# A change to a kernel

A Trainium2 kernel in Tile. Each change is traced through the code before it is run; then its result is given, and at the end why.

## The inputs

From the reference program:

~~~python
D_MODEL = 2048
BATCH = 1
SEQ = 256
DEPTH = 2
DEC_BATCH = 8
DEC_SEQ = 8
PAST_LEN = 2048
PAGE_SIZE = 128
A_HEADS = 8
A_HEAD_DIM = D_MODEL // 16
A_WIDTH = A_HEADS * A_HEAD_DIM
MOBA_BLOCK = 256
MOBA_TOPK = 3
MOBA_Q_CHUNK = 32
REL_BUCKETS = 32
REL_MAX_DIST = 128
B_HEADS = 4
B_HEAD_DIM = D_MODEL // 8
B_WIDTH = B_HEADS * B_HEAD_DIM
MLSTM_CHUNK = 64
C_WIDTH = D_MODEL
CONV_K = 3
N_EVEN = (DEPTH + 1) // 2
N_ODD = DEPTH // 2
EVEN_SPLITS = (A_WIDTH,) * 4 + (B_WIDTH,) * 5 + (B_HEADS, B_HEADS)
EVEN_IN = sum(EVEN_SPLITS)
EVEN_MIX = A_WIDTH + B_WIDTH
ODD_IN = 4 * C_WIDTH
ALPHA = (2.0 * DEPTH) ** 0.25
BETA = (8.0 * DEPTH) ** -0.25
LN_EPS = 1e-5
kernel_name = 'moba_mlstm_shortconv_deepnorm_step'
~~~

The reference program's inputs, by name, type and shape:

~~~text
x_prompt: float32 [1, 256, 2048]
x_sample: float32 [8, 8, 2048]
cache_k: float32 [1, 160, 128, 8, 128]
cache_v: float32 [1, 160, 128, 8, 128]
page_table: int32 [8, 16]
state_C: float32 [1, 8, 4, 256, 256]
state_n: float32 [1, 8, 4, 256]
state_m: float32 [1, 8, 4]
state_conv: float32 [1, 8, 2, 2048]
w_in_even: float32 [1, 2048, 9224]
w_out_even: float32 [1, 2048, 2048]
mlstm_gate_bias: float32 [1, 8]
mlstm_norm_g: float32 [1, 1024]
rel_bias: float32 [8, 32]
w_in_odd: float32 [1, 2048, 8192]
w_out_odd: float32 [1, 2048, 2048]
conv_w: float32 [1, 3, 2048]
ln_g: float32 [2, 2048]
ln_b: float32 [2, 2048]
~~~

## The kernel

This version passes the check below. Parts that the changes do not touch are left out, as marked.

~~~python
import math
from contextlib import ExitStack
import concourse.bass as bass
import concourse.tile as tile
from concourse import mybir
from concourse._compat import with_exitstack
F32 = mybir.dt.float32
F32R = mybir.dt.float32r
I32 = mybir.dt.int32
AF = mybir.ActivationFunctionType
OP = mybir.AluOpType
AX = mybir.AxisListType
# ... lines 13 to 15 left out
T = 256
NB = 8
NS = 8
N = T + NB * NS
KT = D // 128
AH = 8
BH = 4
DK = 256
NPG = 16
NPOOL = 160
NEG = -1e30
ALPHA = (2.0 * 2) ** 0.25
EPS = 1e-5
SCALE = 128 ** -0.5
EVEN_TILES = 73
N_TILES = EVEN_TILES + 16 + 64 + 16
C_ID, C_CM, C_SM, C_LT, C_OB, C_END = 0, 128, 256, 320, 384, 392
S_LG, S_LB, S_NG, S_CW, S_GB, S_M0, S_REL, S_HIST, S_END = 0, 32, 64, 72, 120, 122, 130, 138, 394
HOLD = "hold"
# ... lines 35 to 38 left out
BETWEEN = 4
SLACK = 0.1
LATE = 3.5
def _rev(ap, first, n):
    return bass.AP(tensor=ap.tensor, offset=ap.offset + first, ap=[list(ap.ap[0]), [-1, n]])
def _free(ap, off, dims):
    return bass.AP(tensor=ap.tensor, offset=ap.offset + off, ap=[list(ap.ap[0])] + [list(d) for d in dims])
class Plan:
    def __init__(self):
        self.pe = self.act = self.dve = self.dma = self.t = 0.0
    def spend(self, engine, cost):
        self.t = max(getattr(self, engine), self.t) + cost
        setattr(self, engine, self.t)
        self.t += 0.1
# ... lines 53 to 58 left out
class Metered:
    def __init__(self, plan, engine, obj, fixed, rate):
        self.__dict__.update(plan=plan, engine=engine, obj=obj, cost=(fixed, rate))
    def __getattr__(self, name):
        return self.plan.metered(self.engine, getattr(self.obj, name), *self.cost)
class Chain:
    def __init__(self, plan):
        self.plan = plan
        self.queue = []
        self.urgent = []
        self.done = set()
        self.names = set()
        self.held = False
        self.t = 0.0
    def add(self, name, gen):
        self.names.add(name)
        self.queue.append((name, gen, self.plan.t))
    def add_urgent(self, name, gen):
        self.urgent.append((name, gen, self.plan.t))
    def step(self, paced=False):
        while self.queue or self.urgent:
# ... lines 80 to 84 left out
            if paced and (t > self.plan.pe + SLACK or self.plan.dve > self.plan.pe + LATE):
                return False
            self.plan.t = t
            try:
                self.held = next(gen) is HOLD
                self.t = self.plan.t
                return True
            except StopIteration:
                self.t = self.plan.t
                self.held = False
                self.done.add(name)
                self.queue.pop(0)
        return False
    def until(self, name):
        while name not in self.done:
            assert self.queue or self.urgent, name
            self.step()
    def flush(self):
        while self.step():
            pass
@with_exitstack
def trunk_kernel(ctx, tc, x_in, kc, vc, pages, cst_in, seg_in, hot_in, small_in, c0_in, n0_in, w_in,
                 y_out, k_out, v_out, cp_out, cs_out, n_out, m_out, conv_out):
    nc = tc.nc
# ... lines 109 to 116 stand in the diff
        plan.spend("pe", 0.11)
        plan.t -= 0.1
        nc.tensor.transpose(out, in_, identity)
    ctx.enter_context(tc.manual_schedule())
    pc = ctx.enter_context(tc.tile_pool(name="pc", bufs=1))
    px = ctx.enter_context(tc.tile_pool(name="px", bufs=1))
    st = ctx.enter_context(tc.tile_pool(name="st", bufs=1))
    ps = ctx.enter_context(tc.tile_pool(name="ps", bufs=1, space=PSUM))
    dr = ctx.enter_context(tc.tile_pool(name="dr", bufs=1, space=DRAM))
    def bank(tag, bufs, shape=(128, 512)):
        return ps.tile(list(shape), F32, name=tag, tag=tag, bufs=bufs)
    lin_bank = lambda: bank("lin", 2)
    kv_bank = lambda: bank("kv", 3)
    a_bank = lambda: bank("mA", 1)
# ... lines 131 to 134 left out
    pt = pc.tile([1, NB * NPG], I32, name="pt")
    eps = pc.tile([128, 1], F32, name="eps")
    ones = pc.tile([128, 128], F32, name="ones")
    ident = cst[:, C_ID:C_ID + 128]
# ... lines 139 to 141 left out
    onb = cst[:, C_OB:C_OB + 8]
    Xh = px.tile([128, KT, N], F32R, name="Xh")
    Xl = px.tile([128, KT, N], F32R, name="Xl")
    M = px.tile([128, KT, N], F32, name="M")
    def split(h, l, src):
        act(h, src, AF.Copy)
        dve.tensor_tensor(l, src, h.bitcast(F32), op=OP.subtract)
    items = []
    podd = {}
    LIN = "lin"
    class Lin:
        def __init__(self, ct, post, tag=LIN, x=None, n=N):
            self.ct, self.post, self.tag, self.x, self.n, self.ps = ct, post, tag, x or even_x, n, None
# ... lines 155 to 161 stand in the diff
            self.split = split
    def lin_load(ct, half):
        def f(raw):
            nc.sync.dma_start(raw, w_in[ct, half])
        return f
    def lin_pe(lt, half):
        def f(hl, between):
            h, l = hl
            if half == 0:
                if f"post{lt.ct - 2}" in C.names:
                    C.until(f"post{lt.ct - 2}")
                lt.ps = lin_bank() if lt.tag == LIN else kv_bank()
            o = lt.ps[:, :lt.n]
            for k in range(8):
                kt = half * 8 + k
                c = slice(k * 128, k * 128 + 128)
                xh, xl = lt.x(kt)
                mm(o, lhsT=h[:, c], rhs=xh, start=kt == 0, stop=False)
                mm(o, lhsT=h[:, c], rhs=xl, start=False, stop=False)
                mm(o, lhsT=l[:, c], rhs=xh, start=False, stop=kt == KT - 1)
                if k == 3:
                    between()
        return f
    def lin_items(lt):
        return [Item(lin_load(lt.ct, half), lin_pe(lt, half), (lambda lt=lt: lt.post(lt.ps[:, :lt.n])) if half else None)
                for half in range(2)]
    def group_items(lts, step):
        out = []
        for half in range(2):
            its = [Item(lin_load(lt.ct, half), None, (lambda lt=lt: lt.post(lt.ps[:, :N])) if half else None)
                   for lt in lts]
            def pe(hls, between, half=half):
                if half == 0:
                    for lt in lts:
                        lt.ps = lin_bank() if lt.tag == LIN else kv_bank()
                for k0 in range(0, 8, step):
                    for lt, (h, l) in zip(lts, hls):
                        for k in range(k0, k0 + step):
                            kt = half * 8 + k
                            c = slice(k * 128, k * 128 + 128)
                            o = lt.ps[:, :N]
                            xh, xl = lt.x(kt)
                            mm(o, lhsT=h[:, c], rhs=xh, start=kt == 0, stop=False)
                            mm(o, lhsT=h[:, c], rhs=xl, start=False, stop=False)
                            mm(o, lhsT=l[:, c], rhs=xh, start=False, stop=kt == KT - 1)
# ... lines 207 to 210 left out
    A, B, C = Chain(plan), Chain(plan), Chain(plan)
    nc.scalar.preload_act_table_set("natural_log_exp_and_others")
    dve.memset(ones, 1.0 / D)
    dve.memset(eps, EPS)
    warm = b_bank()
    for _ in range(13):
        mm(warm[:, :128], lhsT=ones, rhs=ones, start=True, stop=True)
    def x_load(a, b):
        nc.sync.dma_start(M[:, a:b, :], x_in[:, a:b, :])
# ... lines 220 to 231 stand in the diff
    kT = p1_.tile([128, AH, N], F32, name="kT")
    vp = p1_.tile([128, 2, AH, 128], F32, name="vp")
    early = pa_.tile([128, 2048 + 128], F32, name="S", tag="S", bufs=2)
    hot = early[:32, 0:1024]
    rel = dr.tile([8, 512], F32, name="rel")
    def bias_rows():
        r = b_bank()
        mm(r[:8, :512], lhsT=small[:32, S_REL:S_REL + 8], rhs=hot[:, :512], start=True, stop=True)
        yield HOLD
# ... lines 241 to 249 stand in the diff
            act(qT[:, h, :], p[:, :T], AF.Copy)
            dve.tensor_copy(qs[:, h, :], p[:, T:])
        return f
    k_seen = [0]
# ... lines 254 to 261 stand in the diff
    def post_v(h):
        def f(p):
            if h >= 2:
                B.until(f"v{h - 2}")
            v = p1_.tile([128, N], F32, name="vstage", tag="vstage", bufs=2)
            act(v, p, AF.Copy)
            nc.gpsimd.dma_start(v_out[h], v)
            B.add(f"v{h}", v_natural(h, v))
        return f
    def v_natural(h, v):
        yield
        t = b_bank()
        transpose(t[:, 0:128], v[:, 0:128], ident)
        transpose(t[:, 128:256], v[:, 128:256], ident)
        transpose(t[:64, 256:384], v[:, 256:320], ident)
# ... lines 277 to 285 stand in the diff
        act(out, out, AF.Exp, scale=-1.0)
        act(out, out, AF.Ln, bias=1.0)
        yield
        dve.scalar_tensor_tensor(out, p, 0.0, out, op0=OP.min, op1=OP.subtract)
        yield
        act(out if last is None else last, out, AF.Exp)
        yield
    def gate_tile():
        return podd["p"].tile([128, N], F32, name="sg", tag="sg", bufs=2) if podd else pa_.tile([128, N], F32, name="sg", tag="sg")
    def post_ga(h):
        def g(p):
            sg = gate_tile()
            yield from sigmoid(p, sg)
            dve.tensor_tensor(M[:, h, :], p, sg, op=OP.mult)
            B.add(f"attn{h}", prompt_head(h))
        return lambda p: C.add(f"post{cga[h]}", g(p))
    def prompt_head(h):
        bt = p1_.tile([128, 256], F32, name="bt", tag="bt", bufs=2)
        nc.gpsimd.dma_start(bt, bass.AP(tensor=rel.tensor, offset=rel.offset + 512 * h, ap=[[1, 128], [1, 256]]))
        s = b_bank()
        mm(s[:, 0:128], lhsT=qT[:, h, 0:128], rhs=kT[:, h, 0:128], start=True, stop=True)
        mm(s[:, 128:384], lhsT=qT[:, h, 128:256], rhs=kT[:, h, 0:256], start=True, stop=True)
        yield HOLD
        S = p1_.tile([128, 384], F32, name="pS", tag="pS")
        st4 = p1_.tile([128, 8], F32, name="st4", tag="st4", bufs=2)
        dve.scalar_tensor_tensor(S[:, 0:128], s[:, 0:128], SCALE, _rev(bt, 127, 128), op0=OP.mult, op1=OP.add)
        dve.scalar_tensor_tensor(S[:, 128:384], s[:, 128:384], SCALE, _rev(bt, 255, 256), op0=OP.mult, op1=OP.add)
        dve.tensor_reduce(st4[:, 0:1], S[:, 0:128], axis=AX.X, op=OP.max, negate=True)
        dve.tensor_reduce(st4[:, 1:2], S[:, 128:384], axis=AX.X, op=OP.max, negate=True)
        yield
        act(S[:, 0:128], S[:, 0:128], AF.Exp, bias=st4[:, 0:1], accum_out=st4[:, 2:3])
        act(S[:, 128:384], S[:, 128:384], AF.Exp, bias=st4[:, 1:2], accum_out=st4[:, 3:4])
        yield
        dve.reciprocal(st4[:, 4:6], st4[:, 2:4])
        dve.tensor_scalar(S[:, 0:128], S[:, 0:128], st4[:, 4:5], None, op0=OP.mult)
        dve.tensor_scalar(S[:, 128:384], S[:, 128:384], st4[:, 5:6], None, op0=OP.mult)
        yield
        t = b_bank()
        for j in range(3):
            transpose(t[:, j * 128:j * 128 + 128], S[:, j * 128:j * 128 + 128], ident)
        yield HOLD
        P = p1_.tile([128, 384], F32, name="pP", tag="pP")
        act(P, t[:, :384], AF.Copy)
        yield
        o = b_bank()
        mm(o[:, 0:256], lhsT=vp[:, 0, h, :], rhs=P[:, 0:256], start=True, stop=False, skip_group_check=True)
        mm(o[:, 128:256], lhsT=vp[:, 1, h, :], rhs=P[:, 256:384], start=False, stop=True, skip_group_check=True)
# ... lines 333 to 431 stand in the diff
        wi = w.rearrange("p (i j) -> p i j", i=8)
        wi2 = w2.rearrange("p (i j) -> p i j", i=8)
        gj = G[:, None, :].to_broadcast([128, 8, 8])
        gi = G[:, :, None].to_broadcast([128, 8, 8])
        dve.tensor_tensor(wi, gj, gi, op=OP.is_gt)
        dve.tensor_tensor(wi2, gj, gi, op=OP.is_equal)
        dve.tensor_tensor(wi2, wi2, ltri, op=OP.mult)
        dve.tensor_tensor(w, w, w2, op=OP.add)
        dve.tensor_reduce(r[:, 0:8], wi, axis=AX.X, op=OP.add)
        dve.tensor_scalar(r[:, 8:16], r[:, 0:8], 2.5, NEG, op0=OP.is_ge, op1=OP.mult)
        yield
        dve.tensor_reduce(r[:, 16:20], S[:, :1024].rearrange("p (n k) -> p n k", n=4), axis=AX.X, op=OP.max)
        yield
        dve.tensor_reduce(r[:, 20:24], S[:, 1024:2048].rearrange("p (n k) -> p n k", n=4), axis=AX.X, op=OP.max)
        yield
        dve.tensor_reduce(r[:, 24:25], S[:, 2048:2112], axis=AX.X, op=OP.max)
        dve.tensor_tensor(r[:, 16:24], r[:, 16:24], r[:, 8:16], op=OP.add)
        dve.tensor_reduce(r[:, 25:26], r[:, 16:25], axis=AX.X, op=OP.max, negate=True)
        dve.tensor_scalar(r[:, 32:40], r[:, 8:16], r[:, 25:26], None, op0=OP.add)
        yield
        for n in range(8):
            act(S[:, n * 256:n * 256 + 256], S[:, n * 256:n * 256 + 256], AF.Exp, bias=r[:, 32 + n:33 + n],
                accum_out=r[:, 40 + n:41 + n])
            if n % 2:
                yield
# ... lines 457 to 553 stand in the diff
    written = {}
    qm, km = {}, {}
    def open_mlstm():
        B.flush()
        p1.__exit__(None, None, None)
        ml.pool = tc.tile_pool(name="p2", bufs=1)
        ml.p = ml.pool.__enter__()
        ml.ST = ml.p.tile([128, 448], F32, name="dt", tag="dt")[:, 0:N]
        ml.seg = ml.p.tile([128, 3, DK], F32, name="hn", tag="hn").rearrange("p j d -> p (j d)")[0:4, 0:2 * N]
        ml.n0 = ml.p.tile([128, BH, 2, NB], F32, name="n0")
# ... lines 564 to 571 left out
        ml.ks = ml.p.tile([128, DK], F32R, name="kws")
        ml.vs = ml.p.tile([128, 2, DK], F32R, name="vms")
# ... lines 574 to 576 left out
        ml.on = ml.p.tile([128, 8], F32R, name="on")
        act(ml.on, onb, AF.Copy)
# ... lines 579 to 581 left out
    def post_gate(p):
        P2 = ml.p
        g6 = M[:, 10:16, :]
# ... lines 585 to 587 left out
        act(gi, p[0:4], AF.Identity, bias=small[0:4, S_GB:S_GB + 1])
        act(gf, p[32:36], AF.Identity, bias=small[0:4, S_GB + 1:S_GB + 2])
        dve.scalar_tensor_tensor(t, gf, -1.0, gf, op0=OP.mult, op1=OP.max)
        yield
        act(t, t, AF.Exp, scale=-1.0)
        act(t, t, AF.Ln, bias=1.0)
        yield
        dve.scalar_tensor_tensor(lf, gf, 0.0, t, op0=OP.min, op1=OP.subtract)
        dve.tensor_tensor_scan(bb, ml.seg[:, 0:N], lf, 0.0, op0=OP.mult, op1=OP.add)
        a = ml.ST[0:4, :]
        dve.tensor_tensor(a, gi, bb, op=OP.subtract)
# ... lines 599 to 601 left out
        s8 = lambda ap, o: _free(ap, T + o, [[8, 8]])
        dve.tensor_tensor(s8(am, 0), s8(a, 0), m0, op=OP.max)
        dve.tensor_tensor_scan(Mx, ml.seg[:, N:2 * N], am, NEG, op0=OP.add, op1=OP.max)
# ... lines 605 to 695 left out
    def mlstm_head(hd):
# ... lines 697 to 753 left out
        for j, (c, n) in enumerate(TOK):
# ... lines 755 to 761 left out
            else:
                mm(o, lhsT=dt[:64, 384:448], rhs=vn[:64, 2, :257], start=True, stop=False, skip_group_check=True)
                for kt in range(2):
                    mm(t[:64, 256:257], lhsT=ml.qn[:, kt, :], rhs=vn[:, 0, 256:257], start=False, stop=False,
                       skip_group_check=True)
# ... lines 767 to 797 left out
        act(rs, var, AF.Ln, bias=eps)
        act(rs, rs, AF.Exp, scale=-0.5)
# ... lines 800 to 903 left out
        act(y, var, AF.Ln, bias=eps)
        act(y, y, AF.Exp, scale=-0.5)
# ... lines 906 to 919 left out
        its[0].before = fn
# ... lines 921 to 925 left out
    ct = 0
# ... lines 927 to 931 left out
    cq, ck, cv, cga = take(8), take(8), take(8), take(8)
# ... lines 933 to 938 left out
    def first_load(raw):
        begun.append(raw)
        if len(begun) == 3:
            for kind, a, b in START:
                if kind == "x":
                    x_load(a, b)
                else:
                    c = slice(512 * b, 512 * b + 512)
                    nc.sync.dma_start(begun[a][:, c], w_in[cq[a], 0][:, c])
    def first_split(h, l, raw):
        begun.append((h, l, raw))
        if len(begun) == 6:
            for kind, a, b in START:
                if kind == "x":
                    x_split(a, b)
                else:
                    c = slice(512 * b, 512 * b + 512)
                    split(*(t[:, c] for t in begun[3 + a]))
    def load_8(raw, load=lin_load(cq[0], 1)):
        x_load(8, 12)
        load(raw)
    def load_12(raw, load=lin_load(cq[2], 1)):
        load(raw)
        x_load(12, 16)
        for t, src in ((small, small_in), (pt, pages), (hot, hot_in), (cst, cst_in)):
            nc.sync.dma_start(t, src)
    items += group_items(first[:3], 4)
    for it in items[:3]:
        it.load, it.split = first_load, first_split
    items[3].load, items[3].split = load_8, lambda *t: (x_split(8, 12), split(*t))
    items[5].load, items[5].split = load_12, lambda *t: (split(*t), x_split(12, 16))
    for lt in first[3:]:
        items += lin_items(lt)
    lh = []
    for h, c in enumerate(ck):
        lh += lin_items(Lin(c, post_k(h)))
    for h in range(AH):
        lh += lin_items(Lin(cv[h], post_v(h)))
        lh += lin_items(Lin(cga[h], post_ga(h)))
    def first_gate(p):
        open_mlstm()
        C.add(f"post{g_ct}", post_gate(p))
    g_ct = take(1)[0]
    lh += lin_items(Lin(g_ct, first_gate))
    for step in MLSTM_ORDER:
        for n, c in enumerate(take(6 if step[0] == "h" else 4)):
            i = int(step[1])
            if step[0] == "h":
                lh += lin_items(Lin(c, (post_qm, post_km, post_vm)[n // 2](i, n % 2)))
# ... lines 988 to 1000 stand in the diff
    used = 2
    free = len(lh) - TAIL
    head, n_head = HEAD
# ... lines 1004 to 1017 stand in the diff
        items += lh[used:max(goal, used)]
# ... lines 1019 to 1025 stand in the diff
    items[-1].pre = last_half
    def to_out_even():
        for n in (8, 10, 12):
            split_x(n, n + 2)
            C.step()
        C.flush()
        split_x(14, 16)
        ml.pool.__exit__(None, None, None)
        pa.__exit__(None, None, None)
        g = tc.tile_pool(name="po", bufs=1)
# ... lines 1036 to 1044 left out
        act(X2["eye"], ident, AF.Copy)
        act(X2["minus"], ones, AF.Copy, scale=-1.0)
        for ft in range(4):
            residual_load(ft)
        for i, o in enumerate((S_LG, S_LB)):
            split(X2["h"][:, :, N + i], X2["l"][:, :, N + i], small[:, o:o + KT])
    X2 = {}
    class Late:
        def tile(self, *a, **k):
            return podd["p"].tile(*a, **k)
    late = Late()
    xr = {}
    def residual_load(ft):
        if ft < KT:
            xr[ft] = late.tile([128, N], F32, name="xr", tag="xr", bufs=5)
            nc.gpsimd.dma_start(xr[ft], x_in[:, ft, :])
    make = ln_tile(0, late, residual_load, lambda ft: xr[ft])
    lts = [Lin(c, make(ft), "kv") for ft, c in enumerate(take(16))]
    its = []
    for lt in lts:
        its += lin_items(lt)
    items += mark_before(its, to_out_even)
    def ln_even():
        yield from ln_finish(late)
        nc.scalar.preload_act_table_set("silu_and_others")
        B.done.add("stats")
    def to_odd():
        B.add("ln", ln_even())
    def odd_x(kt):
        return X2["h"][:, kt, :], X2["l"][:, kt, :]
    def normed(p):
        B.until("stats")
# ... lines 1077 to 1091 left out
    def post_xin(ft):
        def f(p):
            c = odd.pop(("c", ft))
            U = X2["U"][ft % 2]
            act(_free(U, 258, [[10, 8], [1, 2]]), small[:, S_HIST + 16 * ft:S_HIST + 16 * ft + 16].rearrange("p (b k) -> p b k", b=8),
                AF.Copy)
            t, a = normed(p)
            dve.scalar_tensor_tensor(U[:, 2:258], t[:, :T], a, c[:, :T], op0=OP.subtract, op1=OP.mult)
            dve.scalar_tensor_tensor(_free(U, 260, [[10, 8], [1, 8]]), s3(t[:, T:]), a, s3(c[:, T:]),
                                     op0=OP.subtract, op1=OP.mult)
            w = lambda k: small[:, S_CW + 16 * k + ft:S_CW + 16 * k + ft + 1]
            y = late.tile([128, 336], F32, name="yc", tag="yc", bufs=2)
            act(y, U[:, 0:336], AF.Identity, scale=w(0))
# ... lines 1105 to 1107 left out
            act(ncv[:, ft, 0:2], U[:, 256:258], AF.Copy)
            act(ncv[:, ft, 2:18].rearrange("p (b k) -> p b k", b=8), _free(U, 266, [[10, 8], [1, 2]]), AF.Copy)
# ... lines 1110 to 1113 left out
    def post_g(ft):
        def f(p):
# ... lines 1116 to 1118 left out
            act(sg, t, AF.Silu, scale=-1.0, bias=a)
            dve.scalar_tensor_tensor(sg[:, :T], sg[:, :T], -1.0, y[:, :T], op0=OP.mult, op1=OP.mult)
            dve.scalar_tensor_tensor(s3(sg[:, T:]), s3(sg[:, T:]), -1.0, _free(y, 258, [[10, 8], [1, 8]]),
# ... lines 1122 to 1124 left out
    def post_b(ft):
        def f(p):
            sg = odd.pop(("m", ft))
            t, a = normed(p)
            dve.scalar_tensor_tensor(sg, t, a, sg, op0=OP.subtract, op1=OP.mult)
            split(Xh[:, ft, :], Xl[:, ft, :], sg)
            ln_norm(ft, ln.mean, ln.y)
            ln_affine(0, ft, M[:, ft, :])
        return f
    lts = []
    for ft in range(KT):
        for kind in (post_c, post_xin, post_g, post_b):
            lts.append(Lin(take(1)[0], kind(ft), "kv", x=odd_x, n=N + 2))
    its = []
    for lt in lts:
        its += lin_items(lt)
    items += mark_before(its, to_odd)
    make = ln_tile(1, late, lambda ft: None, lambda ft: M[:, ft, :])
    for ft, c in enumerate(take(16)):
        its = lin_items(Lin(c, make(ft), "kv"))
        if ft == 0:
            its[0].before = B.flush
        if ft == KT - 1:
# ... lines 1148 to 1179 stand in the diff
        C.step(True)
        B.step(True)
        A.step(True)
    def posts():
        nonlocal pending
        again = []
        for f, t in pending:
            plan.t = t
            f = f()
            if callable(f):
                again.append((f, plan.t))
        pending = again
    ahead(HL)
    i = 0
    while i < len(items):
        it = items[i]
        g = it.group
        if it.before:
            posts()
            posts()
            plan.t = plan.pe
            it.before()
        if it.pre:
            plan.t = plan.pe
            it.pre()
        while n_split < i + g:
            ahead(i + g)
        plan.t = max(ready[i + n] for n in range(g))
        if g > 1:
# ... lines 1209 to 1222 stand in the diff
        f()
    finish = ln_finish(late)
    next(finish)
    total, sh, sl = (late.tile([128, N], t, name=n, tag=n) for n, t in (("lst", F32), ("lsh", F32R), ("lsl", F32R)))
    dve.tensor_tensor(total, ln.s[:, 0, :], M[:, KT - 1, :], op=OP.add)
    split(sh, sl, total)
    for _ in finish:
        pass
    split(X2["h"][:, KT - 1, :N], X2["l"][:, KT - 1, :N], M[:, KT - 1, :])
    banks = [kv_bank, kv_bank, kv_bank, lin_bank, lin_bank, c_bank, a_bank, b_bank]
    for ft in range(KT):
        t = banks[ft % 8]()[:, :N]
        mm(t, lhsT=X2["eye"], rhs=X2["h"][:, ft, :N], start=True, stop=False)
        mm(t, lhsT=X2["eye"], rhs=X2["l"][:, ft, :N], start=False, stop=False)
        mm(t, lhsT=X2["minus"], rhs=sh, start=False, stop=False)
        mm(t, lhsT=X2["minus"], rhs=sl, start=False, stop=True)
        o = M[:, ft, :]
# ... lines 1240 to 1244 left out
        else:
            act(o, o, AF.Identity, scale=g, bias=b)
        nc.sync.dma_start(y_out[ft], o)
    podd["g"].__exit__(None, None, None)
def _bucket(d):
# ... lines 1250 to 1252 left out
    large = 16 + (np.log(nf / np.float32(16)) / np.float32(math.log(128 / 16)) * np.float32(16)).astype(np.int32)
    return np.where(n < 16, n, np.minimum(large, 31))
def _constants():
# ... lines 1256 to 1259 left out
    cst[:, C_CM:C_CM + 128] = np.where(i[:, None] <= i[None, :], 0.0, NEG)
    j = np.arange(64)
    ok = (j[:, None] // 8 == j[None, :] // 8) & (j[:, None] <= j[None, :])
    cst[:64, C_SM:C_SM + 64] = np.where(ok, 0.0, NEG)
# ... lines 1264 to 1270 left out
    hot[:, 512:] = np.where(d < 0, NEG, 0.0)
# ... lines 1272 to 1277 left out
def _tiles(w, cols, rows=range(KT)):
# ... lines 1279 to 1283 left out
def kernel(x_prompt, x_sample, cache_k, cache_v, page_table, state_C, state_n, state_m, state_conv,
# ... lines 1285 to 1292 left out
    kc = np.ascontiguousarray(
        np.asarray(cache_k)[0].reshape(NPOOL, 128, 2, 4, 128).transpose(0, 2, 4, 3, 1).reshape(NPOOL, 2, 128, 512))
    vc = np.ascontiguousarray(np.asarray(cache_v)[0].reshape(NPOOL, 128, 1024))
# ... lines 1296 to 1353 left out
~~~

## The check

Each version is built for the chip and then run in the instruction-level simulator with its race detector on. The run must end, and the outputs must be finite and agree with the reference within bounds. A version can fail by a data race, a semaphore race, a deadlock, NaN or inf, wrong values, a read of memory that it has not written, or a refusal by the build. The simulator fills memory that was never written with NaN and refuses most reads of bytes that still belong to an earlier tile. Tile gives a tile its slot at its first write; tiles of one tag take their slots in the order in which the code first writes them, while other ready work may be reordered; a deadlock over slots is found when the kernel is built.

## Change 1, to the kernel above

~~~diff
--- before.py
+++ after.py
@@ -109,8 +109,8 @@
     plan = Plan()
     act = plan.metered("act", nc.scalar.activation, 0.07, 0.00086)
     dve = Metered(plan, "dve", nc.vector, 0.06, 0.00105)
-    def mm(out, lhsT, rhs, **k):
-        plan.spend("pe", math.prod(rhs.shape[1:]) * (4 if rhs.dtype == F32 else 1) / 2400)
+    def mm(out, lhsT, rhs, passes=4, **k):
+        plan.spend("pe", math.prod(rhs.shape[1:]) * (passes if rhs.dtype == F32 else 1) / 2400)
         plan.t -= 0.1
         nc.tensor.matmul(out, lhsT=lhsT, rhs=rhs, **k)
     def transpose(out, in_, identity):
@@ -155,7 +155,7 @@
     def even_x(kt):
         return Xh[:, kt, :], Xl[:, kt, :]
     class Item:
-        def __init__(self, load, pe, post=None, before=None, pre=None):
+        def __init__(self, load, pe, post=None, before=None, pre=None, split=split):
             self.load, self.pe, self.post = load, pe, post
             self.before, self.pre = before, pre
             self.group = 1
@@ -220,12 +220,13 @@
     pa = tc.tile_pool(name="pa", bufs=1)
     pa_ = pa.__enter__()
     qs = pa_.tile([128, AH, 64], F32, name="qs")
-    ks = pa_.tile([128, AH, 2, 64], F32R, name="ks")
-    vs = pa_.tile([128, AH * 128], F32R, name="vs")
-    qpad = [pa_.tile([128, AH, 128], F32R, name=f"qpad{i}") for i in range(2)]
-    dt15 = pa_.tile([128, 136], F32, name="dt15")
-    for q in qpad:
-        nc.gpsimd.memset(q.bitcast(F32), 0.0)
+    ks = pa_.tile([128, AH, 64], F32, name="ks")
+    vs = pa_.tile([64, AH * 128], F32, name="vs")
+    qp = pa_.tile([128, AH, 4, 32], F32, name="qp")
+    dt15 = pa_.tile([128, 2, 136], F32, name="dt15")
+    om = pa_.tile([128, 12], F32, name="om")
+    nc.gpsimd.memset(qp, 0.0)
+    nc.gpsimd.memset(om, NEG)
     p1 = tc.tile_pool(name="p1", bufs=1)
     p1_ = p1.__enter__()
     qT = M[:, 8:16, 0:T]
@@ -241,9 +242,13 @@
         row = early[:8, 1024:1536]
         dve.tensor_tensor(row, r[:8, :512], hot[:8, 512:1024], op=OP.add)
         nc.gpsimd.dma_start(rel, row)
-        for b2 in range(2):
-            nc.gpsimd.dma_start(dt15[64 * b2:64 * b2 + 64],
-                                bass.AP(tensor=rel.tensor, offset=rel.offset + 120, ap=[[512, 8], [1, 8], [1, 136]]))
+        for hf in range(2):
+            for j in range(4):
+                nc.gpsimd.dma_start(dt15[32 * j:32 * j + 32, hf, :],
+                                    bass.AP(tensor=rel.tensor, offset=rel.offset + 512 * (4 * hf + j) + 120,
+                                            ap=[[0, 4], [1, 8], [1, 136]]))
+        dve.tensor_tensor(om[:, 4:8], onb[:, 0:4], onb[:, 4:8], op=OP.add)
+        dve.tensor_scalar(om[:, 4:8], om[:, 4:8], 1.0, -NEG, op0=OP.subtract, op1=OP.mult)
         yield
     def post_q(h):
         def f(p):
@@ -254,8 +259,7 @@
     def post_k(h):
         def f(p):
             act(kT[:, h, :], p, AF.Copy)
-            act(ks[:, h, 0, :], p[:, T:], AF.Copy)
-            dve.tensor_tensor(ks[:, h, 1, :], p[:, T:], ks[:, h, 0, :].bitcast(F32), op=OP.subtract)
+            dve.tensor_copy(ks[:, h, :], p[:, T:])
             nc.gpsimd.dma_start(k_out[h], kT[:, h, :])
             k_seen[0] += 1
         return f
@@ -277,9 +281,7 @@
         yield HOLD
         c = slice(h * 128, h * 128 + 128)
         act(vp[:, :, h, :], t[:, :256].rearrange("p (j d) -> p j d", j=2), AF.Copy)
-        act(vs[:64, c], t[:64, 256:384], AF.Copy)
-        yield HOLD
-        dve.tensor_tensor(vs[64:128, c], t[:64, 256:384], vs[:64, c].bitcast(F32), op=OP.subtract)
+        dve.tensor_copy(vs[:, c], t[:64, 256:384])
         yield
     def sigmoid(p, out, last=None):
         act(out, p, AF.Abs)
@@ -333,99 +335,77 @@
         yield HOLD
         dve.tensor_tensor(M[:, h, 0:T], o[:, 0:256], M[:, h, 0:T], op=OP.mult)
         yield
-    class Pair:
-        pass
-    pairs = [Pair() for _ in range(NB // 2)]
+    class Unit:
+        def __init__(self, n):
+            self.n, self.quad, self.half = n, n // 2, n % 2
+            self.kps, self.PT = {}, {}
+    units = [Unit(n) for n in range(4)]
+    pv_groups = [0]
     def page(b, j):
         return nc.sync.value_load(pt[0:1, b * NPG + j:b * NPG + j + 1], min_val=0, max_val=NPOOL - 1)
-    k_page = {}
-    def k_load(b, blk, half):
+    def k_load(u, blk, b4):
         def f(raw):
             r = raw.rearrange("p (g f) -> p g f", g=2)
-            if half == 0:
-                k_page[b, blk] = [page(b, 2 * blk + j) for j in range(2)]
-            for j, n in enumerate(k_page[b, blk]):
-                nc.sync.dma_start(r[:, j, :], kc[bass.ds(n, 1), half].rearrange("o p f -> (o p) f"))
+            for j in range(2):
+                n = page(4 * u.quad + b4, 2 * blk + j)
+                nc.sync.dma_start(r[:, j, :], kc[bass.ds(n, 1), u.half].rearrange("o p f -> (o p) f"))
         return f
-    def v_load(b, j):
+    def v_load(u, b4, pp):
         def f(raw):
-            nc.sync.dma_start(raw, vc[bass.ds(page(b, j), 1)].rearrange("o p f -> (o p) f"))
+            r = raw.rearrange("p (g f) -> p g f", g=2)
+            for j in range(2):
+                n = page(4 * u.quad + b4, 2 * pp + j)
+                nc.sync.dma_start(r[:, j, :], vc[bass.ds(n, 1), :, 512 * u.half:512 * u.half + 512]
+                                  .rearrange("o p f -> (o p) f"))
         return f
-    def k_start(p):
-        pr = pairs[p]
-        if p:
-            A.until(f"own{p - 1}")
-        for b2 in range(2):
-            b = 2 * p + b2
-            src = qs[:, :, 8 * b:8 * b + 8]
-            hi = _free(qpad[b2], 64 * b2, [[136, 8], [1, 8]])
-            lo = _free(qpad[b2], 64 * (1 - b2), [[136, 8], [1, 8]])
-            act(hi, src, AF.Copy)
-            dve.tensor_tensor(lo, src, hi.bitcast(F32), op=OP.subtract)
-    def k_own(p):
-        pr = pairs[p]
+    def k_start(quad):
+        for b in range(4):
+            c = 8 * b
+            src = qs[:, :, 32 * quad + c:32 * quad + c + 8]
+            if b % 2:
+                act(qp[:, :, b, c:c + 8], src, AF.Copy)
+            else:
+                dve.tensor_copy(qp[:, :, b, c:c + 8], src)
+    def k_own(u):
         o = a_bank()
-        for b2 in range(2):
-            b = 2 * p + b2
-            for h in range(AH):
-                mm(o[:, 16 * b2:16 * b2 + 16], lhsT=qpad[b2][:, h, :], rhs=ks[:, h, :, 8 * b:8 * b + 8],
-                   start=h == 0, stop=h == 7)
-        yield HOLD
-        t = pa_.tile([128, 32], F32, name="town", tag="town")
-        for b2 in range(2):
-            b = 2 * p + b2
-            hi, lo = slice(64 * b2, 64 * b2 + 64), slice(64 - 64 * b2, 128 - 64 * b2)
-            act(t[hi, 0:16], o[lo, 16 * b2:16 * b2 + 16], AF.Copy, scale=SCALE)
-        yield HOLD
-        for b2 in range(2):
-            b = 2 * p + b2
-            hi = slice(64 * b2, 64 * b2 + 64)
-            c = slice(2048 + 8 * b, 2056 + 8 * b)
-            dve.scalar_tensor_tensor(t[hi, 16:32], o[hi, 16 * b2:16 * b2 + 16], SCALE, t[hi, 0:16],
-                                     op0=OP.mult, op1=OP.add)
-            dve.tensor_tensor(t[hi, 0:8], t[hi, 16:24], t[hi, 24:32], op=OP.add)
-            dve.tensor_tensor(pr.S[hi, c], t[hi, 0:8], _rev(dt15[hi], 7, 8), op=OP.add)
-        yield
-    def k_item(p, b2, blk, half):
-        b = 2 * p + b2
-        pr = pairs[p]
-        def pe(hl, between):
-            if half == 0:
-                pr.kps[b2, blk] = kv_bank()
-            kps = pr.kps[b2, blk]
+        for j in range(4):
+            h = 4 * u.half + j
+            mm(o[32 * j:32 * j + 32, :64], lhsT=qs[:, h, 32 * u.quad:32 * u.quad + 32], rhs=ks[:, h, :], passes=2,
+               start=True, stop=True)
+        yield HOLD
+        w = u.S[:, 2048:2112].rearrange("p (b k) -> p b k", b=8)
+        d = dt15[:, u.half, :]
+        bias = bass.AP(tensor=d.tensor, offset=d.offset + 7, ap=[list(d.ap[0]), [0, 8], [-1, 8]])
+        dve.scalar_tensor_tensor(w, o[:, :64].rearrange("p (b k) -> p b k", b=8), SCALE, bias, op0=OP.mult, op1=OP.add)
+        m = om[:, 4 - 4 * u.quad:12 - 4 * u.quad]
+        dve.tensor_tensor(w, w, m[:, :, None].to_broadcast([128, 8, 8]), op=OP.add)
+        yield
+    def k_item(u, blk, b4):
+        def pe(raw, between):
+            if b4 == 0:
+                u.kps[blk] = kv_bank()
+            o = u.kps[blk]
+            v = raw.rearrange("p (g h k) -> p g h k", g=2, h=4)
             for j in range(4):
-                h = 4 * half + j
-                for n, part in enumerate(hl):
-                    v = part.rearrange("p (g h k) -> p g h k", g=2, h=4)[:, :, j, :]
-                    mm(kps[:, :256], lhsT=qpad[b2][:, h, :], rhs=v, start=half + j + n == 0,
-                       stop=half == 1 and j == 3 and n == 1)
+                mm(o[32 * j:32 * j + 32, :256], lhsT=qp[:, 4 * u.half + j, b4, :], rhs=v[:, :, j, :],
+                   passes=2, start=b4 == 0, stop=b4 == 3)
         def post():
-            kps = pr.kps[b2, blk]
-            hi, lo = slice(64 * b2, 64 * b2 + 64), slice(64 - 64 * b2, 128 - 64 * b2)
-            t = pa_.tile([128, 256], F32, name="tk", tag="tk", bufs=2)
-            act(t[hi], kps[lo, :256], AF.Copy, scale=SCALE)
-            def add():
-                dve.scalar_tensor_tensor(
-                    pr.S[hi, blk * 256:blk * 256 + 256], kps[hi, :256], SCALE, t[hi],
-                    op0=OP.mult, op1=OP.add, accum_out=pr.G[hi, blk:blk + 1])
-                if b2 == 1 and blk == 7:
-                    start_softmax(p)
-            return add
+            act(u.S[:, blk * 256:blk * 256 + 256], u.kps.pop(blk)[:, :256], AF.Identity, scale=SCALE,
+                accum_out=u.G[:, blk:blk + 1])
+            if blk == 7:
+                A.add(f"softmax{u.n}", softmax(u))
         def pre():
-            if (b2, blk, half) == (0, 0, 0):
-                pr.S = pa_.tile([128, 2048 + 128], F32, name="S", tag="S", bufs=2)
-                pr.G = pa_.tile([128, 8], F32, name="G", tag="G", bufs=2)
-                dve.memset(pr.S[:, 2048:2112], NEG)
-            if (p, b2, blk, half) == (0, 1, 6, 0) or p and (b2, blk, half) == (0, 0, 0):
+            if (blk, b4) == (0, 0):
+                u.S = pa_.tile([128, 2048 + 128], F32, name="S", tag="S", bufs=2)
+                u.G = pa_.tile([128, 8], F32, name="G", tag="G", bufs=2)
+            if (u.n, blk, b4) == (0, 7, 0) or u.n and (blk, b4) == (0, 0):
                 assert k_seen[0] == AH
-                A.add_urgent(f"own{p}", k_own(p))
-        return Item(k_load(b, blk, half), pe, post if half else None, pre=pre)
-    def start_softmax(p):
-        A.add(f"softmax{p}", softmax(p))
-    def softmax(p):
-        pr = pairs[p]
-        S, G = pr.S, pr.G
-        dve.tensor_tensor(S[:, 1920:2048], S[:, 1920:2048], _rev(dt15, 135, 128), op=OP.add)
+                A.add_urgent(f"own{u.n}", k_own(u))
+        return Item(k_load(u, blk, b4), pe, post if b4 == 3 else None, pre=pre, split=False)
+    def softmax(u):
+        S, G = u.S, u.G
+        d = dt15[:, u.half, :]
+        dve.tensor_tensor(S[:, 1920:2048], S[:, 1920:2048], _rev(d, 135, 128), op=OP.add)
         w = pa_.tile([128, 64], F32, name="w", tag="w")
         w2 = pa_.tile([128, 64], F32, name="w2", tag="w2")
         r = pa_.tile([128, 64], F32, name="r", tag="r")
@@ -457,97 +437,79 @@
         act(S[:, 2048:2112], S[:, 2048:2112], AF.Exp, bias=r[:, 25:26], accum_out=r[:, 48:49])
         yield
         dve.tensor_reduce(r[:, 49:50], r[:, 40:49], axis=AX.X, op=OP.add)
-        dve.reciprocal(r[:, 50:51], r[:, 49:50])
-        dve.tensor_copy(S[:, 2112:2176], S[:, 2048:2112])
-        pr.rinv = pa_.tile([128, 2], F32, name="rinv", tag="rinv", bufs=2)
-        for b2 in range(2):
-            for o in (0, 64):
-                dve.tensor_copy(pr.rinv[o:o + 64, b2:b2 + 1], r[64 * b2:64 * b2 + 64, 50:51])
-        yield
-        for b2 in range(2):
-            for g in range(4):
-                yield from p_group(p, b2, g)
-            t = a_bank()
-            c = slice(64 * b2, 64 * b2 + 64)
-            transpose(t[:, :64], S[c, 2048:2176], ident[c, c])
-            yield HOLD
-            PO = pa_.tile([128, 128], F32R, name="PO", tag="PO", bufs=2)
-            act(PO[:, 0:64], t[:, :64], AF.Copy)
-            yield HOLD
-            dve.tensor_tensor(PO[:, 64:128], t[:, :64], PO[:, 0:64].bitcast(F32), op=OP.subtract)
-            pr.PT[b2, 4] = PO
-            A.done.add(f"pt{p}.{b2}.4")
-            yield
-    def p_group(p, b2, g):
-        pr = pairs[p]
-        while 4 * b2 + g >= pr.pv_done + 3:
+        u.rinv = pa_.tile([128, 2], F32, name="rinv", tag="rinv", bufs=2)
+        dve.reciprocal(u.rinv[:, 0:1], r[:, 49:50])
+        dve.tensor_scalar(S[:, 2048:2112], S[:, 2048:2112], u.rinv[:, 0:1], None, op0=OP.mult)
+        yield
+        for g in range(4):
+            yield from p_group(u, g)
+        t = a_bank()
+        transpose(t[:64, :128], S[:, 2048:2112], ident)
+        yield HOLD
+        u.PO = pa_.tile([64, 128], F32, name="PO", tag="PO", bufs=2)
+        act(u.PO, t[:64, :128], AF.Copy)
+        A.done.add(f"po{u.n}")
+        yield
+    def p_group(u, g):
+        while 4 * u.n + g >= pv_groups[0] + 3:
             yield
         t = a_bank()
-        rows = slice(64 * b2, 64 * b2 + 64)
         for j in range(4):
             c = (4 * g + j) * 128
-            transpose(t[:, j * 64:j * 64 + 64], pr.S[rows, c:c + 128], ident[rows, rows])
-        yield HOLD
-        PT = pa_.tile([128, 4, 128], F32R, name="PT", tag="PT", bufs=3)
-        tv = t[:, :256].rearrange("p (j c) -> p j c", c=64)
-        act(PT[:, :, 0:64], tv, AF.Copy)
-        yield HOLD
-        dve.tensor_tensor(PT[:, :, 64:128], tv, PT[:, :, 0:64].bitcast(F32), op=OP.subtract)
-        pr.PT[b2, g] = PT
-        A.done.add(f"pt{p}.{b2}.{g}")
-        yield
-    def v_item(p, g, b2, j):
-        b = 2 * p + b2
-        pg = 4 * g + j
-        pr = pairs[p]
+            transpose(t[:, j * 128:j * 128 + 128], u.S[:, c:c + 128], ident)
+        yield HOLD
+        PT = pa_.tile([128, 4, 128], F32, name="PT", tag="PT", bufs=3)
+        act(PT, t.rearrange("p (j c) -> p j c", c=128), AF.Copy)
+        u.PT[g] = PT
+        A.done.add(f"pt{u.n}.{g}")
+        yield
+    def v_item(u, g, b4, pp):
         def pre():
-            if pg == 15 and p + b2 == 0:
-                C.until(f"post{cga[-1]}")
-                B.until("v7")
-            if pg == 0:
-                pr.v[b2] = [kv_bank() for _ in range(2)]
-            if j == 0:
-                A.until(f"pt{p}.{b2}.{g}")
-            if pg == 15:
-                A.until(f"pt{p}.{b2}.4")
-        def pe(hl, between):
-            w = pr.PT[b2, g][:, j, :]
-            for hf in range(2):
-                for n, part in enumerate(hl):
-                    mm(pr.v[b2][hf], lhsT=w, rhs=part[:, hf * 512:hf * 512 + 512], start=pg == 0 and n == 0, stop=False)
-            if pg == 15:
-                for hf in range(2):
-                    mm(pr.v[b2][hf], lhsT=pr.PT[b2, 4], rhs=vs[:, hf * 512:hf * 512 + 512], start=False, stop=True)
-            if j == 3:
-                pr.pv_done += 1
+            if (g, b4, pp) == (0, 0, 0):
+                u.v = kv_bank()
+            if (b4, pp) == (0, 0):
+                A.until(f"pt{u.n}.{g}")
+            if (g, b4, pp) == (3, 3, 1):
+                if u.n == 0:
+                    C.until(f"post{cga[-1]}")
+                    B.until("v7")
+                A.until(f"po{u.n}")
+        def pe(raw, between):
+            r = raw.rearrange("p (g f) -> p g f", g=2)
+            for n in range(2):
+                for j in range(4):
+                    mm(u.v[32 * j:32 * j + 32, 128 * b4:128 * b4 + 128],
+                       lhsT=u.PT[g][:, 2 * pp + n, 32 * j:32 * j + 32], rhs=r[:, n, 128 * j:128 * j + 128], passes=2,
+                       start=g == b4 == pp == n == 0, stop=g == 3 and pp == n == 1, skip_group_check=True)
+            if b4 == 3 and pp == 1:
+                pv_groups[0] += 1
         def post():
-            if pg == 15:
-                v_evac(p, b2)
-        return Item(v_load(b, pg), pe, post, pre=pre)
-    def v_evac(p, b2):
-        b = 2 * p + b2
-        pr = pairs[p]
-        if b:
-            A.until(f"out{b - 1}")
-        O = pa_.tile([128, AH * 128], F32, name="O", tag="O")
-        for hf in range(2):
-            act(O[:, hf * 512:hf * 512 + 512], pr.v[b2][hf], AF.Identity, scale=pr.rinv[:, b2:b2 + 1])
-        A.add_urgent(f"out{b}", v_out_task(b, O))
-    def v_out_task(b, O):
-        yield
-        for hf in range(2):
-            t = a_bank()
-            for j in range(4):
-                c = (4 * hf + j) * 128
-                transpose(t[:, j * 128:j * 128 + 128], O[:, c:c + 128], ident)
-            yield HOLD
-            u = pa_.tile([128, 4, 8], F32, name="u", tag="u", bufs=2)
-            act(u, _free(t, 64 + 32 * hf, [[136, 4], [1, 8]]), AF.Copy)
-            yield HOLD
-            dve.tensor_tensor(u, _free(t, 32 * hf, [[136, 4], [1, 8]]), u, op=OP.add)
-            m = M[:, 4 * hf:4 * hf + 4, T + 8 * b:T + 8 * b + 8]
-            dve.tensor_tensor(m, m, u, op=OP.mult)
-            yield
+            if u.n:
+                A.until(f"out{u.n - 1}")
+            O = pa_.tile([128, 4, 128], F32, name="O", tag="O")
+            act(O, u.v.rearrange("p (b d) -> p b d", b=4), AF.Identity, scale=u.rinv[:, 0:1])
+            A.add_urgent(f"out{u.n}", v_out_task(u, O))
+        return Item(v_load(u, b4, 2 * g + pp), pe, post if (g, b4, pp) == (3, 3, 1) else None, pre=pre, split=False)
+    def v_out_task(u, O):
+        yield
+        t = a_bank()
+        for j in range(4):
+            h = 4 * u.half + j
+            mm(t[:, 32 * j:32 * j + 32], lhsT=vs[:, h * 128:h * 128 + 128], rhs=u.PO[:, 32 * j:32 * j + 32],
+               start=True, stop=True)
+        yield HOLD
+        own = pa_.tile([128, 4, 32], F32, name="u", tag="u")
+        act(own, t[:, :128].rearrange("p (j c) -> p j c", j=4), AF.Copy)
+        yield
+        t = a_bank()
+        for b in range(4):
+            transpose(t[:, b * 128:b * 128 + 128], O[:, b, :], ident)
+        yield HOLD
+        o4 = own.rearrange("p j (b q) -> p j b q", b=4)
+        dve.tensor_tensor(o4, _free(t, 0, [[32, 4], [136, 4], [1, 8]]), o4, op=OP.add)
+        m = M[:, 4 * u.half:4 * u.half + 4, T + 32 * u.quad:T + 32 * u.quad + 32]
+        dve.tensor_tensor(m, m, own, op=OP.mult)
+        yield
     class ML:
         pass
     ml = ML()
@@ -988,13 +950,10 @@
             else:
                 lh += lin_items(Lin(c, (post_om, post_gm)[n % 2](2 * i + n // 2, c)))
     assert ct == EVEN_TILES
-    for pr in pairs:
-        pr.PT, pr.kps, pr.v = {}, {}, {}
-        pr.pv_done = 0
     segs = {}
-    for p in range(NB // 2):
-        segs["K", p] = [k_item(p, b2, blk, half) for b2 in range(2) for blk in range(8) for half in range(2)]
-        segs["V", p] = [v_item(p, g, b2, j) for b2 in range(2) for g in range(4) for j in range(4)]
+    for u in units:
+        segs["K", u.n] = [k_item(u, blk, b4) for blk in range(8) for b4 in range(4)]
+        segs["V", u.n] = [v_item(u, g, b4, pp) for g in range(4) for b4 in range(4) for pp in range(2)]
     order = [it for s in ("K0", "K1", "V0", "K2", "V1", "K3", "V2", "V3") for it in segs[s[0], int(s[1])]]
     lh[1].pre = lambda: (posts(), k_start(0), B.add("bias", bias_rows()))
     items += lh[:2]
@@ -1004,14 +963,13 @@
     for n, it in enumerate(order):
         if n == 32:
             items += lh[used:used + BETWEEN]
-            items[-BETWEEN].pre = lambda: k_start(1)
             used += BETWEEN
-        if n in (80, 144, 208, 224, 240) and items[-1].post is order[n - 1].post and used < len(lh):
+        if n in (80, 144, 208, 240) and items[-1].post is order[n - 1].post and used < len(lh):
             items.append(lh[used])
             used += 1
-        if n in (88, 152):
+        if n == 92:
             old = it.pre
-            it.pre = lambda old=old, p=n // 64 + 1: (old(), k_start(p))
+            it.pre = lambda old=old: (old(), k_start(1))
         items.append(it)
         done = n + 1
         goal = head * done // n_head if done < n_head else head + (free - head) * (done - n_head) // (len(order) - n_head)
@@ -1019,7 +977,7 @@
         used = max(goal, used)
     items += lh[used:]
     def last_half():
-        A.until(f"out{NB - 1}")
+        A.until("out3")
         B.flush()
         C.flush()
         split_x(0, 8)
@@ -1148,32 +1106,38 @@
             its[0].before = lambda: nc.scalar.preload_act_table_set("natural_log_exp_and_others")
         items += its
     assert ct == N_TILES
-    RAW, HL = 5, 5
-    n_load = n_split = 0
-    pe_done = 0
+    RAW, HL, AHEAD = 9, 4, 14
+    n_load = n_split = splits = used_up = 0
     raws, hls = {}, {}
-    loaded, ready, ended = {}, {}, {}
+    loaded, ready, freed, ended = {}, {}, {}, {}
     pending = []
     def ahead(limit):
-        nonlocal n_load, n_split
+        nonlocal n_load, n_split, splits
         while True:
             moved = False
-            if n_load < len(items) and n_load < n_split + RAW:
+            if n_load < len(items) and (n_load < RAW or n_load - RAW in freed):
                 raws[n_load] = st.tile([128, 1024], F32, name="raw", tag="raw", bufs=RAW)
                 items[n_load].load(raws[n_load])
-                plan.dma = max(plan.dma, ready.get(n_load - RAW, 0.0) + 2.0) + 1.5
+                plan.dma = max(plan.dma, freed.get(n_load - RAW, 0.0) + 2.0) + 1.5
                 loaded[n_load] = plan.dma + 0.9
                 n_load += 1
                 moved = True
-            elif n_split < min(len(items), limit) and n_split < pe_done + HL and n_split < n_load:
-                h = st.tile([128, 1024], F32R, name="sh", tag="sh", bufs=HL)
-                l = st.tile([128, 1024], F32R, name="sl", tag="sl", bufs=HL)
-                plan.t = max(loaded[n_split], ended.get(n_split - HL, 0.0))
-                items[n_split].split(h, l, raws.pop(n_split))
-                ready[n_split] = plan.t
-                hls[n_split] = (h, l)
-                n_split += 1
-                moved = True
+            elif n_split < n_load and n_split < limit:
+                if not items[n_split].split:
+                    hls[n_split] = raws.pop(n_split)
+                    ready[n_split] = loaded[n_split]
+                    n_split += 1
+                    moved = True
+                elif splits < used_up + HL:
+                    h = st.tile([128, 1024], F32R, name="sh", tag="sh", bufs=HL)
+                    l = st.tile([128, 1024], F32R, name="sl", tag="sl", bufs=HL)
+                    plan.t = max(loaded[n_split], ended.get(splits - HL, 0.0))
+                    items[n_split].split(h, l, raws.pop(n_split))
+                    ready[n_split] = freed[n_split] = plan.t
+                    hls[n_split] = (h, l)
+                    n_split += 1
+                    splits += 1
+                    moved = True
             if not moved:
                 return
     def stages():
@@ -1209,14 +1173,17 @@
             it.pe([hls.pop(i + n) for n in range(g)], stages)
         else:
             it.pe(hls.pop(i), stages)
-        pe_done = i
-        for n in range(g):
-            ended[i + n] = plan.pe
         end = plan.pe
         stages()
         posts()
-        ahead(i + HL)
-        pe_done = i + g
+        if it.split:
+            for n in range(g):
+                ended[used_up + n] = end
+            ahead(i + AHEAD)
+            used_up += g
+        else:
+            freed[i] = end
+            ahead(i + AHEAD)
         pending += [(items[i + n].post, end) for n in range(g) if items[i + n].post]
         i += g
     for f, t in pending:
~~~

### Trace

1. Hunks in order.
- `mm` gains `passes`: cost model only.
- `Item` gains the parameter `split=split`.
- `ks`, `vs` become F32 and smaller; `qpad` gives way to `qp` [128,8,4,32]; `dt15` becomes [128,2,136]; new `om` [128,12]; GpSimd memsets.
- `bias_rows`: 8 DMAs into `dt15`; DVE writes `om[:, 4:8]`.
- `post_k`, `v_natural`: plain DVE copies out of PSUM.
- `Unit` (quad, half) replaces `Pair`: loads, `k_start`, `k_own` (mA), `k_item` (kv, 3 slots, column tiles), `softmax`.
- `rinv`, `PO`, `PT`, `v_item`, `v_out_task` rewritten.
- Item order, `k_start` position, `out3`.
- `ahead`: raw 9 slots, sh/sl 4 slots, `freed`, `used_up`.

2. Space, per partition. Pool `st`: (5+5+5)×4 KiB = 60 KiB before, (9+4+4)×4 = 68 KiB after. In `pa`: `ks` −2 KiB, `vs` 4 KiB both times, `qpad` 8 → `qp` 4 KiB, `dt15` +544 B, `tk` −2 KiB, `O` −2 KiB, `u` about +256 B, `town` gone. While `pa` is open the net is about −1 KiB. `st` outlives `pa`, so the `po` phase grows by 8 KiB; its tiles are left out, and the total cannot be formed.

3. `dt15`. The source is `[[0,4],[1,8],[1,136]]`: 32 rows of 136 into 32 partitions. Highest element for head 7: 3584+120+7+135 = 3846 < 4096. Partition 32j+8b+q gets head 4hf+j from offset 120+q, the old row for query q. The Trainium skill, "DMA: Bandwidth & Descriptors", permits a repeating source; the destination names each element once.

4. `om`. `onb` is constant (construction left out); with 8 columns it reads as a one-hot of sequence by row group over 64 rows, either repeated on rows 64..127 or zero there. Column sum c + (c+4) gives 1 where (p//8)%4 = c on rows 0..63. On rows 64..127 the sum depends on the unseen constant: if zero, `om` is NEG in all four columns and heads j = 2, 3 lose their own keys. The printed lines do not decide this. Both inputs start at partition 0. Quad 0 takes `om[:, 4:12]`: batches 0..3 masked by row, 4..7 NEG. Quad 1 takes `om[:, 0:8]`: batches 0..3 NEG, 4..7 by row. NEG+NEG = −2e30 stays finite.

5. `k_own`. Output partitions 32j..32j+32, 64 columns, each `start=True`; different quadrants clear only their own bits. All 128×64 are written, and `S[:, 2048:2112]` is written whole, so the removed memset is not needed. `bias` reads columns 7..0 for each batch. The removed `A.until(f"own{p-1}")` guarded `qpad`; `k_own` now reads `qs`, which is never rewritten. The urgent queue runs `own` before `softmax`, as the add precedes it.

6. `k_item`. `qp[:, h, b4, :]` is zero except columns 8b4..8b4+8, so four accumulating items fill rows 8b4+q of quadrant j. `start=b4 == 0` is given once per quadrant. `rhs` is [128,2,128], 256 columns. `kc` half u.half holds 4 heads × 128 keys per page, matching `g=2, h=4`. `post` reads 128×256, all written.

7. Is `k_start(1)` placed rightly? The order is K0 0–31, K1 32–63, V0 64–95, K2 96–127, V1 128–159, K3 160–191, V2 192–223, V3 224–255. n = 92 lies after K1, the last quad 0 reader, and before K2. K3 shares quad 1. `k_start(0)` at `lh[1].pre` follows `posts()`, unchanged.

8. `S` slots (2). S2 takes the slot of S0, first written in K2 after index 96; S0's last readers are `p_group(0,3)` and the PO transpose, forced at V0 (3,3,1), index 95. S3 after V1 likewise. `G` and `rinv` follow the same pattern; `rinv` of unit 2 is written after K2 ends, long after V0's post.

9. `PT` slots (3) and the spin. `4n+g >= pv_groups+3` yields. At V0 g=3: `pv_groups` = 3, 3 ≥ 6 false. `until("po0")` passes. `softmax1` queues behind `softmax0`; at V1 g=0, 4 ≥ 7 false. `until("out{n-1}")` is served from the urgent queue; the selection lines 80–84 are left out. The spin yields without HOLD, so mA is free. PT index m is written only once group m−3 has been traced.

10. kv banks (3). K blocks: a bank is taken at b4=0 and its post is traced after the next item's matmuls, so at most two live. `u.v` is taken in `pre` at V start: live are the last K block and `u.v`. K2 start: v0 (post pending) and the new block. V2 → V3: v2 and v3. Interleaved `lh` items use lin banks. No more than 3 tiles are ever needed.

11. `v_item` accumulation. `start` is true for j = 0..3 at g=b4=pp=n=0, clearing the bank in each quadrant. The Trainium skill, "PSUM — Partial Sum Buffer", states that later groups on disjoint columns then overwrite at their first matmul. b4 = 1..3 use columns 128b4.., so they overwrite, then add. All matmuls have K=128, a single row tile. Page index: item pp passes 2g+pp, page 4g+2pp+n, equal to `PT[g][:, 2pp+n]`. `stop` at g=3 per b4 has no effect on bits. Rows of other batches in column block b4 are finite and unused.

12. Output. `O[32j+8b+q, b4, d]` is scaled by `rinv`; the own part was scaled before the transpose. `transpose(t[:64,:128], S[:,2048:2112], ident)` gives keys × rows; `vs` has 64 partitions, K=64 matches `PO`. After the transposes the wanted column is 128b+32j+8b+q = 32j+136b+q, as `_free` states; maximum 96+408+7 = 511. One PSUM input only. `m` columns T+32quad.. match. `vs` and the gate in `M` are forced at V0's last `pre`; `out0` is added after it.

13. `Item.split`. Line `self.split = split` now stores the parameter, so `split=False` takes hold. Group items are built with the default.

14. `ahead`. Load n waits for `freed[n−9]`, set at the split or after the item's matmuls are traced, so, but for raws 0 and 1, whose splits `first_split` puts off, a raw slot's readers precede the next write in trace order. Start: `ahead(HL=4)` loads 0..8, splits 0..3, loads on to 12. i=0, g=3: then `used_up` = 3. i=3: `ahead(6)` splits 4, 5 as 4 < 7. `used_up` rises after `ahead`, so splits hold at most 4 slots. `ended.get` and `freed.get` have defaults. An unsplit item i is passed on once loaded; i−9 is freed by then. `first_load` needs 3 raws and `first_split` 6 entries; both hold.

15. Does a sync load stall on a raw slot whose reader needs a later load? The reader is item n−9, whose data was queued earlier; K and V items need only PE, DVE, ACT and GpSimd work traced before them. No cycle appears.

16. Weighing. No printed line fails. Open are the `onb` rows 64..127, the 8 KiB growth in the `po` phase, and acceptance of fp32 column tiles at partition 96. The riskiest new access is the shared `u.v` bank, closed by `start=g == b4 == pp == n == 0` with disjoint columns. The forecast is a pass.

Verdict before the run: it passes the check (chance of passing: 62 in 100).

### Result

The version deadlocked.

~~~text
DeadlockException: Deadlock detected!
Tile lin_2985 (needed by I-2986, InstMatmult from kernel.py::115) is waiting for a slot of tag 'lin' (without tag= or offset=, a tile's tag is its name) of pool 'ps' (bufs=2); all of that tag's slots are held by lin_2403, lin_2822.
Tile sh_3045 (needed by I-3047, InstActivation from kernel.py::57) is waiting for a slot of tag 'sh' (without tag= or offset=, a tile's tag is its name) of pool 'st' (bufs=4); all of that tag's slots are held by sh_2760, sh_2818, sh_2901, sh_2935.
Tile raw_3130 (needed by I-3131, InstDMACopy from kernel.py::165) is waiting for a slot of tag 'raw' (without tag= or offset=, a tile's tag is its name) of pool 'st' (bufs=9); all of that tag's slots are held by raw_2739, raw_2797, raw_2851, raw_2880, raw_2943, raw_2964, raw_3022, raw_3024, raw_3095.
If the tiles on a line above must be live at the same time, raise bufs= for their tag or give some of them another tag.
  line 1304, in kernel: with tile.TileContext(nc) as tc:
~~~

## Trying a fix

The message has `lin_2985`, needed by matmult I-2986, waiting on `lin_2403` and `lin_2822`, while I-3047 waits for `sh_3045`. Likely both holders are gate tiles. `lh` runs `cv[h]`, `cga[h]` alternately, but `lin_pe` waits on `post{lt.ct - 2}`; for `cga[h]` that is `cga[h-2]`, four tiles back. `post_v` reads its tile directly, whereas `post_ga` queues its reads in `C`, stepped by pace unless a `C.until` or `C.flush` forces them. So gates h-2 and h-1 can both be unread when `v` h writes. Their ACT reads then follow I-3047, whose `sh` slots wait for matmuls behind I-2986. The change's new pacing (`AHEAD`, item order, `freed`) set this off. The repair must trace gate h-1's reads before gate h takes a bank, so in `lin_pe`; later numbers are consecutive and already served.

~~~diff
--- before.py
+++ after.py
@@ -171,4 +171,6 @@
                 if f"post{lt.ct - 2}" in C.names:
                     C.until(f"post{lt.ct - 2}")
+                if lt.ct in cga and f"post{lt.ct - 1}" in C.names:
+                    C.until(f"post{lt.ct - 1}")
                 lt.ps = lin_bank() if lt.tag == LIN else kv_bank()
             o = lt.ps[:, :lt.n]
~~~

At gate h, gate h-1 is now read first. At `v` h only gate h-1 can be unread. No tile is added and `post_ga` waits on no other chain, so the wait ends. The risk is a fault hidden behind this one: the unseen rows 64..127 of `onb`, or the 8 KiB growth of `st` in the `po` phase. Chance of passing: 72 in 100.

The patched version passed the check.

The run confirms that tracing gate h-1 to its end before gate h takes a bank removes the deadlock; the patched version was not run on a chip. That is a cure. It gives up the pacing of those last gate steps. For `cga[0]` and `cga[1]`, `ct - 2` names `cv[6]` and `cv[7]`, so "that is `cga[h-2]`" holds only from h = 2. That both holders are gate tiles stays a reading, which the run does not test.

## Why change 1 failed

`lin` has two slots, so a new tile can be written only once a holder's readers have run. A reader traced after the new tile's first matmul can still run, unless work ahead of it in its own queue, or work whose result it needs, waits for that matmul; here a split does. `tc.manual_schedule()` keeps each engine's instructions in the order in which the kernel wrote them, so a late reader cannot pass the stalled split. The guard was just as wrong in the passing kernel; there only pacing traced each gate's reads in time.

On a chip. The build stops while the instructions are being ordered, so no program exists and nothing reaches a chip.

The trace in hindsight. No step counted `lin` slots. Step 10 dismissed them: "Interleaved `lh` items use lin banks." It assumed that unchanged code kept its order. Step 1 called `passes` "cost model only", yet `plan` decides trace order through `if paced and (t > self.plan.pe + SLACK or ...)`, and the `ahead` hunk rewrites the times fed to it. Step 15's "No cycle appears" examined raw slots only and is false for the kernel, whose raw loads wait downstream of the `lin` cycle. Step 16's "No printed line fails" is false as well: the guard in `lin_pe` is printed.

Setting `take(8)` four times beside the loop that alternates `cv[h]` and `cga[h]` shows the unguarded slot by reading alone; the exact item at which it fires depends on the pacing.

The counts in steps 2, 3, 7 and 12 recount correctly. What step 16 left open (`om`, growth of `st`, column tile at partition 96) stands unchanged in the patched version, which passed in the simulator.

To carry over. When a change alters the cost model or look-ahead that paces deferred work in a manually scheduled kernel, recheck every rotating tag, untouched ones included: where an allocation finds all `bufs` slots held, at least one holder's readers must be traced so that they do not queue behind work waiting for the new tile. Index arithmetic in a forced wait names the right tile only where its offset fits the actual allocation order.
